# A change to a kernel

A Trainium2 kernel in Tile. Each change is traced through the code before it is run; then its result is given, and at the end why.

## The inputs

From the reference program:

~~~python
D_MODEL = 1024
BATCH = 1
SEQ = 512
DEPTH = 2
CHUNK = 64
Q_BLOCK = 128
CONV_DIM = D_MODEL // 2
CONV_WIDTH = 3
HG_HEADS = 4
HG_DK = 128
HG_DV = (D_MODEL // 2) // HG_HEADS
HG_FDIM = HG_HEADS * HG_DK
HG_WIDTH = HG_HEADS * HG_DV
SB_HEADS = 16
SB_HEAD_DIM = D_MODEL // SB_HEADS
SB_WIDTH = SB_HEADS * SB_HEAD_DIM
D_FF = 4 * D_MODEL
N_EVEN = (DEPTH + 1) // 2
N_ODD = DEPTH // 2
AB_IN = 3 * CONV_DIM + 2 * HG_FDIM + 2 * HG_WIDTH
AB_MIX = CONV_DIM + HG_WIDTH
AB_SPLITS = [CONV_DIM, 2 * CONV_DIM, 3 * CONV_DIM,
             3 * CONV_DIM + HG_FDIM, 3 * CONV_DIM + 2 * HG_FDIM,
             3 * CONV_DIM + 2 * HG_FDIM + HG_WIDTH]
EPS = 1e-6
kernel_name = "hybrid_chunk_causal_conv_hgrn2_stickbreak"
_drawn_inputs = setup_inputs
def setup_inputs(seed: int = 0) -> dict:
    key = jax.random.key(seed)
    ks = jax.random.split(key, 20)
    nrm = lambda k, shape, s: jax.random.normal(k, shape, jnp.float32) * s
    gain = lambda k, shape: 1.0 + 0.02 * jax.random.normal(k, shape, jnp.float32)
    return {
        "x": nrm(ks[0], (BATCH, SEQ, D_MODEL), 1.0),
        "c": nrm(ks[1], (BATCH, D_MODEL), 1.0),
        "ada_w": nrm(ks[2], (DEPTH, D_MODEL, 6 * D_MODEL), 0.5 * D_MODEL ** -0.5),
        "ada_b": nrm(ks[3], (DEPTH, 6 * D_MODEL), 0.02),
        "norm_mix": gain(ks[4], (DEPTH, D_MODEL)),
        "norm_mlp": gain(ks[5], (DEPTH, D_MODEL)),
        "w_in_ab": nrm(ks[6], (N_EVEN, D_MODEL, AB_IN), D_MODEL ** -0.5),
        "conv_w": nrm(ks[7], (N_EVEN, CONV_WIDTH, CONV_DIM), CONV_WIDTH ** -0.5),
        "hg_norm": gain(ks[8], (N_EVEN, HG_WIDTH)),
        "lb_logits": nrm(ks[9], (DEPTH + 1, HG_FDIM), 0.1),
        "w_out_ab": nrm(ks[10], (N_EVEN, AB_MIX, D_MODEL), AB_MIX ** -0.5),
        "w_qkv": nrm(ks[11], (N_ODD, D_MODEL, 3 * SB_WIDTH), D_MODEL ** -0.5),
        "q_norm": gain(ks[12], (N_ODD, SB_HEAD_DIM)),
        "k_norm": gain(ks[13], (N_ODD, SB_HEAD_DIM)),
        "w_out_c": nrm(ks[14], (N_ODD, SB_WIDTH, D_MODEL), SB_WIDTH ** -0.5),
        "mlp_w1": nrm(ks[15], (DEPTH, D_MODEL, D_FF), D_MODEL ** -0.5),
        "mlp_w2": nrm(ks[16], (DEPTH, D_FF, D_MODEL), D_FF ** -0.5),
    }
def setup_inputs(seed=0):
    import zlib
    import numpy as np
    out = dict(_drawn_inputs(seed))
    spreads = {}
    factors = {'norm_mix': 4.766,
     'norm_mlp': 25.162,
     'hg_norm': 178.758,
     'lb_logits': 7.009,
     'q_norm': 200.0,
     'k_norm': 200.0,
     'w_qkv': 8.0,
     'w_out_c': 8.0}
    for name, (base, spread) in spreads.items():
        noise = np.random.default_rng([zlib.crc32(name.encode()), seed]).standard_normal(out[name].shape)
        drawn = base * np.exp(spread * noise) if base else spread * noise
        out[name] = __import__('jax').numpy.asarray(drawn.astype(out[name].dtype))
    for name, factor in factors.items():
        out[name] = (out[name] * factor).astype(out[name].dtype)
    return out
~~~

## The kernel

This version passes the check below. Parts that the changes do not touch are left out, as marked.

~~~python
import heapq
import math
import numpy as np
import concourse.bass as bass
from concourse import mybir
F32 = mybir.dt.float32
F32R = mybir.dt.float32r
PAT = mybir.dt.bfloat16
BF16 = mybir.dt.bfloat16
I32 = mybir.dt.int32
U8 = mybir.dt.uint8
AF = mybir.ActivationFunctionType
ALU = mybir.AluOpType
PSUM = bass.MemoryType.PSUM
P = 128
T = 512
NT = 8
EPS = 1e-6
RK = -1024.0 / 27.0
RN = -2.0
# ... lines 21 to 31 stand in the diff
    c[:, C_ID:C_ID + P] = np.eye(P)
    c[:, C_O32:C_O32 + 32] = 1.0 / 128
    for j in range(2):
        c[64 * j:64 * j + 64, C_HS + 16 * j:C_HS + 16 * j + 16] = 1.0 / 64
        c[j:4:2, C_SEL4 + 64 * j:C_SEL4 + 64 * j + 64] = 1.0
    for g in range(4):
        c[32 * g, C_SEL + g * P:C_SEL + g * P + 64] = 1.0
        c[32 * g + 16, C_SEL + g * P + 64:C_SEL + (g + 1) * P] = 1.0
    s = np.arange(P)[:, None]
    t = np.arange(P)[None, :]
    for i in range(7):
        m = 1 << i
        full = (s // (2 * m) == t // (2 * m)) & (s % (2 * m) < m)
        c[:, C_LVL + 64 * i:C_LVL + 64 * (i + 1)] = full[:, np.arange(P) % (2 * m) >= m]
    return c
class Handle:
    def __init__(self, ring=None, t=None):
        self.ring, self.t, self.root, self.birth = ring, t, self, None
        self.writer, self.readers, self.users, self.end = None, [], 0, 0.0
    def parts(self, n=2):
        return [Part(self) for _ in range(n)]
# ... lines 53 to 58 left out
class Ring:
    def __init__(self, make, n):
        self.make, self.slots, self.at, self.gate = make, [None] * n, 0, None
    def new(self):
        return Handle(self)
# ... lines 64 to 67 left out
class Graph:
# ... lines 69 to 71 left out
    def op(self, eng, dur, fn, r=(), w=(), prio=1, at=-9.0, lat=None, after=()):
        o = Op(eng, dur, fn, prio, at, self.LAT if lat is None else lat)
        deps = list(after)
        for h in r:
            if h.writer is not None:
                deps.append(h.writer)
        for h in w:
            deps += h.readers
            if h.writer is not None:
                deps.append(h.writer)
            elif h.root.birth is not None:
                deps.append(h.root.birth)
            elif h.root.ring is not None:
                o.births.append(h.root)
                h.root.birth = o
        for h in r:
            h.readers.append(o)
# ... lines 89 to 94 left out
        self.ops.append(o)
        return o
    def wait(self, o, deps):
        for d in dict.fromkeys(deps):
            if d is not o:
                d.succ.append(o)
# ... lines 101 to 117 left out
    def run(self):
        free, cands, left = self.free, {}, len(self.ops)
        for i, o in enumerate(self.ops):
            o.seq = i
            if not o.pending:
                cands.setdefault(o.eng, []).append(o)
        while left:
# ... lines 125 to 147 left out
            for d in o.succ:
                d.ready = max(d.ready, end + (o.lat if d.eng != o.eng else self.SELF if o.eng != "PE" else 0.0))
                d.pending -= 1
                if not d.pending:
                    cands.setdefault(d.eng, []).append(d)
# ... lines 153 to 157 left out
def trunk(tc, x_d, c_d, rep_d, small_d, const_d, ada_d, ws_d, win_d, wv_d, woab_d, w1_d, w2_d, wqk_d, wvc_d, woc_d, out_d):
# ... lines 159 to 167 left out
    x = [base.tile([P, T], F32, name=f"x{i}", tag=f"x{i}") for i in range(NT)]
# ... lines 169 to 183 left out
    H = halves()
    TN = 2.0
    FULL = slice(0, 512)
# ... lines 187 to 190 left out
    def split_w(raw, of=None):
        new = lambda n, tag: of[0].tile([P, 1024], F32R, name=n, tag=tag) if of else wp.tile([P, 1024], F32R, name=n, tag=n, bufs=4)
        hi, lo = [new(n, of and of[1 + i]) for i, n in enumerate(("whi", "wlo"))]
# ... lines 194 to 196 left out
    def load_w(src, of=None):
# ... lines 198 to 203 left out
    def ks(k):
        return slice(k * P, (k + 1) * P)
    def split(t_, hi, lo, sl=FULL):
        act.copy(hi[:, sl], t_[:, sl])
        dve.tensor_tensor(lo[:, sl], t_[:, sl], hi[:, sl].bitcast(F32), op=ALU.subtract)
    def rsqrt(ms, m, c, y):
        dve.tensor_scalar(m, ms, EPS, None, op0=ALU.add)
        rsqrt_of(m, c, y)
    def rsqrt_of(m, c, y):
        dve.tensor_scalar(y.bitcast(I32), m.bitcast(I32), -0.5, 1597463007.0, op0=ALU.mult, op1=ALU.add)
        dve.tensor_tensor(c, y, y, op=ALU.mult)
        dve.tensor_tensor(c, c, m, op=ALU.mult)
        dve.scalar_tensor_tensor(c, c, -10.0 / 3, c, op0=ALU.add, op1=ALU.mult)
        dve.scalar_tensor_tensor(y, c, 5.0, y, op0=ALU.add, op1=ALU.mult)
        dve.tensor_tensor(c, y, y, op=ALU.mult)
        dve.tensor_tensor(c, c, m, op=ALU.mult)
        dve.scalar_tensor_tensor(y, c, -64.0 / 3, y, op0=ALU.add, op1=ALU.mult)
# ... lines 221 to 226 left out
        act.activation(y, a, AF.Exp, scale=-0.5, bias=ls_b)
        rsqrt_step(ms, a, y)
    def rsqrt_step(ms, a, y):
        dve.scalar_tensor_tensor(a, ms, EPS, y, op0=ALU.add, op1=ALU.mult)
        dve.tensor_tensor(a, a, y, op=ALU.mult)
        dve.scalar_tensor_tensor(y, a, -3.0, y, op0=ALU.add, op1=ALU.mult)
    def log_exp_tables():
        tc.keep_in_program_order(act.preload_act_table_set("natural_log_exp_and_others"))
    adap_s = ExitStack()
    adap = pool("adap", stack=adap_s)
    mx_s = ExitStack()
    mp = pool("mix", stack=mx_s)
    mps_s = ExitStack()
    mps = pool("mps", PSUM, mps_s)
    def acc():
        return mps.tile([P, T], F32, name="acc", tag="acc", bufs=4)
    def lv():
        return mps.tile([P, T], F32, name="lv", tag="lv", bufs=2)
    def misc():
        return mps.tile([P, T], F32, name="misc", tag="misc", bufs=2)
    sacc = [acc() for _ in range(4)] + [lv() for _ in range(2)]
    msp = [misc()[:, :256] for _ in range(2)]
    sacc += [misc() for _ in range(2)]
    cb = adap.tile([P, 1024], F32, name="cb")
    start_s = ExitStack()
    start_s.enter_context(tc.manual_schedule(engines={mybir.EngineType.PE, mybir.EngineType.DVE, mybir.EngineType.Activation,
                                                      mybir.EngineType.SP}))
    dve.memset(eps_b, LS * EPS)
    dve.memset(ls_b, 0.5 * math.log(LS))
    dve.memset(ones, 1.0 / 1024)
    zeros = mp.tile([P, 256], BF16, name="zeros")
    dve.memset(zeros, 0.0)
    log_exp_tables()
    c8 = mp.tile([8, P], F32, name="c8")
    s8 = mp.tile([P, P], F32, name="s8", tag="T256")
    rep8 = mp.tile([P, 1024], F32, name="rep8", tag="Ft")
    dve.memset(s8, 0.0)
    pool_e.memset(rep8, 0.0)
    lg = [small[:, S_LB + 4 * r:S_LB + 4 * r + 4] for r in range(3)]
    mx, ex, rs = lb[:, 8:12], base.tile([P, 12], F32, name="lbe"), lb[:, 4:8]
    gain = adap.tile([P, 32], F32, name="gain")
    adb = adap.tile([P, 96], F32, name="adb")
    def prepare_columns():
        dve.tensor_scalar(gain, small[:, S_NMIX:S_NMIX + 32], 1.0 / RN, None, op0=ALU.mult)
        dve.tensor_copy(adb, small[:, S_ADAB:S_ADAB + 96])
        for l in range(2):
            for v in (SCALE1, SCALE2):
                c = adb[:, l * 48 + v * 8:l * 48 + v * 8 + 8]
                dve.tensor_scalar(c, c, 1.0, None, op0=ALU.add)
# ... lines 276 to 280 left out
    def lower_bound_end():
        dve.tensor_tensor(rs, ex[:, 0:4], ex[:, 4:8], op=ALU.add)
        dve.tensor_tensor(rs, rs, ex[:, 8:12], op=ALU.add)
        dve.reciprocal(rs, rs)
        dve.tensor_tensor(lb[:, 0:4], ex[:, 0:4], rs, op=ALU.mult)
        dve.tensor_scalar(lb[:, 4:8], lb[:, 0:4], -1.0, 1.0, op0=ALU.mult, op1=ALU.add)
# ... lines 287 to 292 left out
    def ada_dot(l, v, f, raw):
        scr = adap.tile([P, 1024], BF16, name="ascr", tag="ascr", bufs=1)
        col = l * 48 + v * 8 + f
        dve.tensor_tensor_reduce(out=scr, in0=raw, in1=cb, scale=1.0, scalar=0.0, op0=ALU.mult, op1=ALU.add,
# ... lines 297 to 299 left out
    def ada_done(l, v, f0, f1):
        c0, c1 = l * 48 + v * 8 + f0, l * 48 + v * 8 + f1
        if v in (SCALE1, SCALE2):
# ... lines 303 to 305 left out
            dve.tensor_tensor(gsc[:, o0:o1], modr[:, c0:c1], adb[:, c0:c1], op=ALU.add)
            dve.tensor_tensor(gsc[:, o0:o1], gsc[:, o0:o1], gain[:, g + f0:g + f1], op=ALU.mult)
        else:
            dve.tensor_tensor(modc[:, c0:c1], modr[:, c0:c1], adb[:, c0:c1], op=ALU.add)
# ... lines 310 to 313 left out
    for l, v in ((0, GATE1), (0, SCALE2), (0, SHIFT2), (0, GATE2), (1, SCALE1), (1, SHIFT1), (1, GATE1), (1, SCALE2),
                 (1, SHIFT2), (1, GATE2)):
        for f in range(8):
            todo.append((l, v, f))
    def background(n):
        for _ in range(min(n, len(todo))):
# ... lines 320 to 323 left out
    hT = [None] * NT
    def new_h():
        for i in range(NT):
            hT[i] = (base.tile([P, T], F32R, name=f"hh{i}", tag=f"hh{i}"), base.tile([P, T], F32R, name=f"hl{i}", tag=f"hl{i}"))
    def h_tile(i, y, sl, l, which, ysl):
# ... lines 329 to 332 left out
        act.activation(hT[i][0][:, sl], t_[:, sl], AF.Identity, bias=sh)
        dve.scalar_tensor_tensor(hT[i][1][:, sl], t_[:, sl], sh, hT[i][0][:, sl].bitcast(F32), op0=ALU.add, op1=ALU.subtract)
    class Norm:
# ... lines 336 to 338 left out
        def add(self, o, sl):
            hs = [h for h in H if sl.start <= h.start < sl.stop]
            if o not in self.direct and not self.begun.intersection(h.start for h in hs):
# ... lines 342 to 344 left out
                act.activation(self.acc[:, sl], x[o][:, sl], AF.Square)
                return
            q = base.tile([P, T], F32, name="nsq", tag="nsq", bufs=2)
            act.activation(q[:, sl], x[o][:, sl], AF.Square)
# ... lines 349 to 351 left out
            else:
                dve.tensor_tensor(self.acc[:, sl], self.acc[:, sl], q[:, sl], op=ALU.add)
        def finish(self, ps, hf):
            sl = H[hf]
            parts = [self.acc] + [self.sq[o, sl.start] for o in self.direct]
            for i, q in enumerate(parts):
                pe.matmul(ps, ones, q[:, sl], start=(i == 0), stop=(i == len(parts) - 1))
            a = base.tile([P, 256], F32, name="na", tag="na")
            y = base.tile([P, 256], F32, name="ny", tag="ny", bufs=2)
            rsqrt_act(ps, a, y)
            for i in range(NT):
                h_tile(i, y, sl, self.l, self.which, slice(0, 256))
    def x_add(o, ps, sl, l, v):
        dve.scalar_tensor_tensor(x[o][:, sl], ps, mcol(l, v, o), x[o][:, sl], op0=ALU.mult, op1=ALU.add)
    new_h()
    def start():
        S = Graph(0.1, SP=1.65, ACT=1.9, DVE=0.95)
        H_ = Handle
        def on(eng, us, fn, r=(), w=(), prio=0, **kw):
            return S.op(eng, us, fn, r, w, prio, **kw)
        def on_dve(n, *a, **kw):
            return on("DVE", dve_us(n), *a, **kw)
        def on_act(n, *a, psum=False, column=False, **kw):
# ... lines 375 to 384 stand in the diff
        nts = Ring(lambda k: base.tile([P, T], F32, name="nt", tag="nt", bufs=2), 2)
        ews, ws = {}, {}
        def load_e(v, f):
            h = ews[v, f] = er[v].new()
            loads.append(load(1.46, lambda: h.t, ada_d[0, v, f], h))
        def load_s(f, src=None):
            h = ws[f] = raws.new()
            loads.append(load(1.46, lambda: h.t, ws_d[f] if src is None else src, h))
        for what in ORDER0.split():
            if what == "c":
                loads.append(load(0.05, c8, c_d, hc))
            elif what == "r":
# ... lines 397 to 404 stand in the diff
                load_e(SCALE1 if what[0] == "a" else SHIFT1, int(what[1]))
        load_s(8, wv_d[0])
        loads.append(load(0.46, cons, const_d[:, :C_KEEP], H_()))
        order = [on("PE", us, lambda: pe.matmul(sacc[5][:, :256], zeros[:, :P], zeros, start=True, stop=True), (), (), 9, at=t0)
                 for t0, us, n in WARM for _ in range(n)]
        on_act(128, lambda: act.activation(s8[0:8], c8, AF.Exp, scale=-1.0), (hc,), (hs8,), -1)
        on("DVE", 1.3, lambda: (dve.tensor_scalar(s8[0:8], s8[0:8], 1.0, None, op0=ALU.add), dve.reciprocal(s8[0:8], s8[0:8]),
                                dve.tensor_tensor(s8[0:8], s8[0:8], c8, op=ALU.mult)), (hc,), (hs8,), -1)
        hcb, hps = H_().parts(), [H_() for _ in range(8)]
        for j in range(2):
            on("PE", 1.3 - 0.45 * j, lambda j=j: [pe.matmul(sacc[j][:, ks(k)], rep8[:, ks(4 * j + k)], s8, start=(k == 0), stop=(k == 3),
                                                  skip_group_check=True) for k in range(4)], (hs8, hrep), (hps[j],))
            if j == 0:
                on_act(T, lambda: act.copy(cb[:, :T], sacc[0]), (hps[0],), (hcb[0],), psum=True, at=CB0)
            else:
                on_dve(T, lambda: dve.tensor_copy(cb[:, T:], sacc[1]), (hps[1],), (hcb[1],))
        hcol = H_()
        on_dve(300, prepare_columns, (hsm,), (hcol,), 3)
        hlb = H_()
        on("DVE", 0.6, lower_bound, (hsm,), (hlb,), 3, at=30.0)
# ... lines 425 to 452 stand in the diff
        for hf, sl in enumerate(H):
            on_act(256, lambda hf=hf, sl=sl: act.activation(a0[:, sl], msp[hf], AF.Ln, scale=LS, bias=eps_b), (hm[hf],), (ha[hf],),
                   psum=True, column=True)
            on_act(256, lambda sl=sl: act.activation(y0[:, sl], a0[:, sl], AF.Exp, scale=-0.5, bias=ls_b), (ha[hf],), (hy[hf],),
                   column=True)
            on_dve(1140, lambda hf=hf, sl=sl: rsqrt_step(msp[hf], a0[:, sl], y0[:, sl]), (hm[hf],), (ha[hf], hy[hf]),
                   hf)
        for k in range(NT):
            hsc, hsh = H_(), H_()
            for v, h in ((SCALE1, hsc), (SHIFT1, hsh)):
                e = ews[v, k]
                on_dve(1024, lambda v=v, e=e, k=k: ada_dot(0, v, k, e.t), (e, *hcb), (h,), 1)
            on_dve(8, lambda k=k: dve.scalar_tensor_tensor(gsc[:, k:k + 1], modr[:, 8 + k:9 + k], adb[:, 8 + k:9 + k], gain[:, k:k + 1],
                                                           op0=ALU.add, op1=ALU.mult), (hcol,), (hsc,), -1)
            on_dve(8, lambda k=k: dve.tensor_tensor(modc[:, k:k + 1], modr[:, k:k + 1], adb[:, k:k + 1], op=ALU.add), (hcol,), (hsh,), -1)
            t_, hh_, hl_ = nts.new(), [H_() for _ in range(2)], [H_() for _ in range(2)]
            tp_ = t_.parts()
            cuts = [(hf, sl, (hf,)) for hf, sl in enumerate(H)] if k < NHALF else [(0, FULL, (0, 1))]
            for hf, sl, fs in cuts:
# ... lines 472 to 478 stand in the diff
                hT[k][1], t_.t, modc[:, k:k + 1], hT[k][0].bitcast(F32), op0=ALU.add, op1=ALU.subtract),
                (hsh, *tp_, *hh_), hl_, 0)
            w = weights_of(S, on_act, on_dve, ws[k], whis.new(), wlos.new())
            for n, (wi, hi_) in enumerate(((0, 0), (1, 0), (0, 1))):
                h = hl_ if hi_ else hh_
                if k == NT - 1:
                    break
                for hf, sl, fs in cuts if not hi_ else [(0, FULL, (0, 1))]:
                    order.append(on("PE", 8 * 0.000417 * (sl.stop - sl.start), lambda k=k, wi=wi, hi_=hi_, sl=sl, w=w: [pe.matmul(
                        sacc[j][:, sl], w[wi].t[:, ks(j)], hT[k][hi_][:, sl], start=(k == 0 and wi == 0 and hi_ == 0 and sl.start == 0),
                        stop=False, skip_group_check=True) for j in range(8)], (w[wi], *[h[f] for f in fs]), hps, 1))
            else:
                continue
            for j in range(8):
                order.append(on("PE", 0.64, lambda k=k, j=j, w=w: [pe.matmul(
                    sacc[j], w[wi].t[:, ks(j)], hT[k][hi_], start=False, stop=(hi_ == 1), skip_group_check=True)
                    for wi, hi_ in ((0, 0), (1, 0), (0, 1))], (*w, *hh_, *hl_), (hps[j],), 1))
        wv0 = weights_of(S, on_act, on_dve, ws[8], whis.new(), wlos.new())
        S.chain(order)
        S.chain(loads)
        S.run()
        return wv0[0].t, wv0[1].t
    def weights_of(S, on_act, on_dve, raw, hi, lo):
        on_act(1024, lambda: act.copy(hi.t, raw.t), (raw,), (hi,), 1)
        on_dve(1024, lambda: dve.tensor_tensor(lo.t, raw.t, hi.t.bitcast(F32), op=ALU.subtract), (raw, hi), (lo,), 1)
        return hi, lo
    wv0 = start()
    start_s.close()
    late_constants()
    order_s = ExitStack()
    order_s.enter_context(tc.manual_schedule(engines={mybir.EngineType.PE}))
    clk, heap, count = [0.0], [], [0]
    def later(delay, fn):
# ... lines 512 to 533 left out
    def do_hf(ps, F_, j, h):
        act.activation(F_[:, j], ps, AF.Sigmoid)
        dve.tensor_scalar(F_[:, j], F_[:, j], lb[:, 4 + h:5 + h], lb[:, h:h + 1], op0=ALU.mult, op1=ALU.add)
# ... lines 537 to 540 left out
    act.copy(Qt[:, 0], sacc[0])
    dve.tensor_copy(Qt[:, 1], sacc[1])
    for j in range(2):
        do_hf(sacc[2 + j], Ft, j, j)
    F2 = mp.tile([P, 2, T], F32, name="F2", tag="F2")
    Q2 = mp.tile([P, 2, T], F32, name="Q2", tag="Q2")
    for j in range(2):
        do_hf(sacc[4 + j], F2, j, 2 + j)
    for j in range(2):
        act.copy(Q2[:, j], sacc[6 + j])
    vt = [mp.tile([P, T], F32, name=f"vt{t}", tag=f"vt{t}") for t in range(4)]
    def v_g():
        vps = [acc() for _ in range(4)]
        w = wv0
        for c in range(4):
            for kk in range(2):
                k = 2 * c + kk
                for t in range(4):
                    wc = slice(kk * T, (kk + 1) * T)
                    hh, hl = hT[k][0][:, ks(t)], hT[k][1][:, ks(t)]
                    pe.matmul(vps[t], hh, w[0][:, wc], start=(k == 0), stop=False)
                    pe.matmul(vps[t], hh, w[1][:, wc], start=False, stop=False)
                    pe.matmul(vps[t], hl, w[0][:, wc], start=False, stop=(k == NT - 1))
# ... lines 564 to 569 left out
    def lin(i, use, *args):
        ps = acc()
        w = load_w(win_d[i])
        for k in range(NT):
            mm3(ps, w, ks(k), hT[k], FULL, k == 0, k == NT - 1)
# ... lines 575 to 577 left out
    def hgrn_pair(hp, F_, Q_):
# ... lines 579 to 582 left out
        dve.tensor_scalar(k1, f1, -1.0, 1.0, op0=ALU.mult, op1=ALU.add)
# ... lines 584 to 591 left out
        yield STEPS[hp][0]
        for j in range(2):
            ps = lv()
            for c in range(4):
                pe.matmul(ps[:, ks(c)], K_[:, j, ks(c)], Q_[:, j, ks(c)], start=True, stop=True)
# ... lines 597 to 599 left out
        def level(i, m):
# ... lines 601 to 611 left out
            for j in range(2):
                for c in range(4):
                    qs = Q_[:, j, ks(c)].rearrange("p (n two m) -> p n two m", two=2, m=m)[:, :, 1, :]
                    o_ = ps[:, (4 * j + c) * 64:(4 * j + c + 1) * 64].rearrange("p (n m) -> p n m", m=m)
                    pe.matmul(o_, K_[:, j, ks(c)], qs, start=True, stop=True)
# ... lines 617 to 621 left out
        def levels01():
            for j in range(2):
                ps = lv()
                for c in range(4):
                    pe.matmul(ps[:, ks(c)], K_[:, j, ks(c)], q01[j][:, c].rearrange("p a b -> p (a b)"), start=True, stop=True)
# ... lines 627 to 634 left out
        for i in range(1, 9):
# ... lines 636 to 649 left out
            yield STEPS[hp][i]
            if i == 1:
                levels01()
                continue
            if i == 7:
                A2 = [mp.tile([P, 768], F32, name=f"A2{j}", tag=f"A2{j}") for j in range(2)]
            if i < 7:
                level(i, m)
                continue
            for j in range(2):
                ps = lv()
                if i == 7:
                    for c in range(2):
                        pe.matmul(ps[:, ks(c)], K_[:, j, ks(2 * c)], Q_[:, j, ks(2 * c + 1)], start=True, stop=True)
                    act.copy(A2[j][:, 0:256], ps[:, 0:256])
                else:
                    for c in range(2):
                        pe.matmul(ps[:, c * 256:(c + 1) * 256], K_[:, j, ks(c)], Q_[:, j, 256:512], start=True, stop=True)
                    act.copy(A2[j][:, 256:768], ps)
                clk[0] += 0.43 if i == 7 else 0.86
        yield STEPS[hp][9]
        for j in range(2):
            h = 2 * hp + j
            po = misc()
            vh = [vt[c][:, ks(h)] for c in range(4)]
            seq = []
            for c in range(4):
                seq.append((po[:, ks(c)], vh[c], A[:, j, ks(c)]))
            for c in range(2):
                seq.append((po[:, ks(2 * c + 1)], vh[2 * c], A2[j][:, ks(c)]))
            for c in range(2):
                seq.append((po[:, 256:512], vh[c], A2[j][:, 256 + c * 256:512 + c * 256]))
            for n_, (o_, l_, r_) in enumerate(seq):
                pe.matmul(o_, l_, r_, start=(n_ == 0), stop=(n_ == len(seq) - 1), skip_group_check=True)
# ... lines 684 to 687 left out
    y = [None] * NT
    def o_norm():
        yield 2.0
        rows = misc()
        for h in range(4):
            q = base.tile([P, T], F32, name="nsq", tag="nsq", bufs=2)
            act.activation(q, osb[h], AF.Square)
# ... lines 695 to 703 left out
        for h in range(4):
            bc = misc()
            pe.matmul(bc, sel[:, ks(h)], ehl[:, 0], start=True, stop=False)
            pe.matmul(bc, sel[:, ks(h)], ehl[:, 1], start=False, stop=True)
# ... lines 708 to 725 left out
    def conv(i):
        p3 = []
        for r in range(3):
            yield from lin(4 + 3 * i + r, p3.append)
# ... lines 730 to 733 left out
            elif r == 1:
# ... lines 735 to 739 left out
                dve.scalar_tensor_tensor(cv, u[:, 1:T + 1], cw[1], cv, op0=ALU.mult, op1=ALU.add)
                dve.scalar_tensor_tensor(cv, u[:, 0:T], cw[0], cv, op0=ALU.mult, op1=ALU.add)
# ... lines 742 to 752 left out
    order = (4, 5, 6, 7, 0, 1, 2, 3)
    def proj(os, w, sl):
        ps = [acc()[:, :sl.stop - sl.start] for _ in os]
        for part in (order[:4], order[4:]):
            for i, o in enumerate(os):
                for k in part:
                    mm3(ps[i], w[i], ks(k), y[k], sl, k == order[0], k == order[-1])
                    yield 0.00125 * (sl.stop - sl.start)
        for i, o in enumerate(os):
            x_add(o, ps[i], sl, 0, GATE1)
            nrm.add(o, sl)
    HALVED = (4, 5, 6, 7)
    PLACES = {5: (mp, "F2", "Q2"), 6: (mp, "Ft", "Kt")}
    run(proj((0, 1, 2), [load_w(woab_d[o]) for o in (0, 1, 2)], FULL))
    for o in range(3, HALVED[0]):
        run(proj((o,), [load_w(woab_d[o])], FULL))
    ws = {o: load_w(woab_d[o], PLACES.get(o)) for o in HALVED}
    for hf in range(2):
        for o in HALVED:
            run(proj((o,), [ws[o]], H[hf]))
        if hf == 0:
            new_h()
            later(TN, lambda: nrm.finish(misc()[:, :256], 0))
# ... lines 776 to 784 left out
    def mlp(l, last, hp, head):
        hid = [None] * 16
        def relu2(j, ps):
# ... lines 788 to 791 left out
            act.activation(s_, r, AF.Square)
            split(s_, *hid[j])
        nrm = Norm(1, 0, (5, 6, 7)) if not last else None
        for hb in range(2):
# ... lines 796 to 798 left out
            for j in range(j0, 16):
                w = load_w(w1_d[l, hb * 16 + j])
                ps = acc()
                for k in range(NT):
                    mm3(ps, w, ks(k), hT[k], FULL, k == 0, k == NT - 1)
# ... lines 804 to 807 left out
            for o in range(8 if hb == 0 else 5):
                ps = acc()
                for c in range(2):
                    w = load_w(w2_d[l, hb, o, c])
                    for k in range(8):
                        mm3(ps, w, ks(k), hk[c * 8 + k], FULL, c == 0 and k == 0, c == 1 and k == 7)
                x_add(o, ps, FULL, l, GATE2)
                if hb == 1:
                    if last:
                        sync.dma_start(out_d[o], x[o])
                    else:
                        nrm.add(o, FULL)
# ... lines 820 to 824 left out
        for o in range(5, 8):
            w = load_w(w2_d[l, 1, o, 0])
            for hf in range(2):
                banks[bank[0] % 8] = o, hf
                ps[o, hf] = acc(256)
                for k in range(8):
                    mm3(ps[o, hf], w, ks(k), hk[k], H[hf], k == 0, False)
        return nrm, ps, banks, hk[8:], [load_w(w2_d[l, 1, o, 1]) for o in range(5, 8)]
    def mlp_head(l, nin, hp):
# ... lines 834 to 837 left out
        def head(hf):
            ps = [acc(256) for _ in range(3)]
            for k in range(NT):
                for j in range(3):
                    mm3(ps[j], w[j], ks(k), hT[k], H[hf], k == 0, k == NT - 1)
                yield 0.96
            for j in range(3):
# ... lines 845 to 847 left out
                act.activation(s_[:, H[hf]], r[:, :256], AF.Square)
                split(s_, *hid[j], H[hf])
# ... lines 850 to 859 left out
    order_s.enter_context(tc.manual_schedule(engines={mybir.EngineType.PE, mybir.EngineType.DVE, mybir.EngineType.Activation,
# ... lines 861 to 865 left out
    def bank_ring(bs):
        r = Ring(lambda k: pp.tile([P, T], F32, name=f"b{bs[k]}", tag=f"b{bs[k]}"), len(bs))
        for k, b in enumerate(bs):
# ... lines 869 to 871 left out
    tail = {k: Handle(t=t_) for k, t_ in ps_t.items()}
# ... lines 873 to 875 left out
    w_tail = [(Handle(t=hi), Handle(t=lo)) for hi, lo in w_t]
# ... lines 877 to 879 left out
    def in_ap(shape, dt, name, n=1):
        r = ring(lambda: ap, shape, dt, name, n)
        ap_rings.append(r)
# ... lines 883 to 885 left out
    def one_tile(ts, i):
        r = Ring(lambda k: ts[i], 1)
        ap_rings.append(r)
# ... lines 889 to 893 left out
    rrs = [in_ap([P, 16], F32, f"r{i}", n) for i, n in enumerate((2, 1, 3, 3))]
    yts = in_ap([P, 16], F32R, "yt", 2)
    xh = {(o, hf): Handle() for o in range(NT) for hf in range(2)}
    new_h()
    def h_parts(tiles):
        ps = [(hi.parts(), lo.parts()) for hi, lo in tiles]
        return [[(hi[hf], lo[hf]) for hi, lo in ps] for hf in range(2)]
    hh = h_parts([[Handle(t=t_) for t_ in hl] for hl in hT])
    def on_act(n, fn, r, w, prio=1, psum=False, column=False, **kw):
        return G.op("ACT", act_us(n, psum, column), fn, r, w, prio, **kw)
    def on_dve(n, fn, r, w, prio=1, **kw):
        return G.op("DVE", dve_us(n), fn, r, w, prio, **kw)
    def on_pe(dur, fn, r, w, prio=0, **kw):
        return G.op("PE", dur, fn, r, w, prio, **kw)
    kg, hkg = base.tile([P, 1], F32, name="kg"), Handle()
# ... lines 909 to 911 left out
    on_dve(100, k_gain, (), (hkg,), 1)
    UNITS = ((1, 0), (2,), (3,))
    def spans_of(i):
        spans, off = [], 0
        for i, b in enumerate(UNITS[i]):
            spans.append((b, off, off + i, P * (b + 1)))
# ... lines 918 to 920 left out
    def open_attention():
# ... lines 922 to 925 left out
        pat, at = ap.tile([P, 2568], PAT, name="pat"), 0
        pool_e.memset(pat, 0.0)
        for i in range(3):
            spans, nn, nw = spans_of(i)
            pats.append(pat[:, at:at + 2 * nw])
# ... lines 931 to 937 left out
    loads = []
    def weights(src, of=None):
        raw, hi, lo = raws.new(), (of or whis).new(), (of or wlos).new()
        loads.append(G.op("SP", 1.5, lambda: sync.dma_start(raw.t, src), (), (raw,), 1, lat=2.1))
        after = () if of is None else [q.writer for q in QQ[7]]
        on_act(1024, lambda: act.copy(hi.t, raw.t), (raw,), (hi,), 1, after=after)
        on_dve(1024, lambda: dve.tensor_tensor(lo.t, raw.t, hi.t.bitcast(F32), op=ALU.subtract), (raw, hi), (lo,), 1)
# ... lines 945 to 950 left out
    class NormTasks:
        def __init__(self, direct, acc=None, begun=()):
            self.direct, self.acc, self.sq, self.begun = direct, (acc or ring(base, [P, T], F32, "nss").new()).parts(), {}, set(begun)
        def add(self, o, hf):
            sl, acc = H[hf], self.acc[hf]
            if o in self.direct or hf in self.begun:
                q = nsqs.new()
                on_act(256, lambda: act.activation(q.t[:, sl], x[o][:, sl], AF.Square), (xh[o, hf],), (q,), 0)
                if o in self.direct:
                    self.sq[o, hf] = q
                else:
                    on_dve(256, lambda: dve.tensor_tensor(acc.t[:, sl], acc.t[:, sl], q.t[:, sl], op=ALU.add), (q, acc), (acc,), 0)
                return
            self.begun.add(hf)
            on_act(256, lambda: act.activation(acc.t[:, sl], x[o][:, sl], AF.Square), (xh[o, hf],), (acc,), 0)
    def finish(parts, hf, l, which, table, at=-9.0):
        sl, ps, a, y = H[hf], miscs.new(), nass.new(), nys.new()
        for i, q in enumerate(parts):
            on_pe(0.44, lambda i=i, q=q: pe.matmul(ps.t[:, :256], ones, q.t[:, sl], start=(i == 0), stop=(i == len(parts) - 1)),
                  (q,), (ps,), 0, at=at)
        m = lambda: ps.t[:, :256]
        on_act(256, lambda: act.activation(a.t, m(), AF.Ln, scale=LS, bias=eps_b), (ps,), (a,), 0, psum=True, column=True, after=table)
        on_act(256, lambda: act.activation(y.t, a.t, AF.Exp, scale=-0.5, bias=ls_b), (a,), (y,), 0, column=True)
        on_dve(256, lambda: dve.scalar_tensor_tensor(a.t, m(), EPS, y.t, op0=ALU.add, op1=ALU.mult), (ps, y), (a,), 0)
        on_dve(256, lambda: dve.tensor_tensor(a.t, a.t, y.t, op=ALU.mult), (y, a), (a,), 0)
        on_dve(256, lambda: dve.scalar_tensor_tensor(y.t, a.t, -3.0, y.t, op0=ALU.add, op1=ALU.mult), (a, y), (y,), 0)
        for i in range(NT):
            t_, g, sh = nts.new(), l * 16 + which * 8 + i, mcol(l, SHIFT1 if which == 0 else SHIFT2, i)
            hi, lo = hh[hf][i]
            on_dve(310, lambda i=i, t_=t_, g=g: dve.scalar_tensor_tensor(t_.t[:, sl], x[i][:, sl], gsc[:, g:g + 1], y.t,
                   op0=ALU.mult, op1=ALU.mult), (xh[i, hf], y), (t_,), 0)
            on_act(256, lambda t_=t_, sh=sh, hi=hi: act.activation(hi.t[:, sl], t_.t[:, sl], AF.Identity, bias=sh), (t_,), (hi,), 0,
                   column=True)
            on_dve(310, lambda t_=t_, sh=sh, hi=hi, lo=lo: dve.scalar_tensor_tensor(lo.t[:, sl], t_.t[:, sl], sh,
                   hi.t[:, sl].bitcast(F32), op0=ALU.add, op1=ALU.subtract), (t_, hi), (lo,), 0)
    QQ, KK, kraw, sqs, rq, oT, vs = {}, {}, {}, {}, {}, {}, {}
    def q_evict(p, ps, cut, sl):
        n, low = sl.stop - sl.start, slice(T + sl.start, T + sl.stop)
        if sl.start == 0:
            QQ[p] = [stqs.new() for _ in range(2)]
        sq = sqs[p, 0, sl.start] = nsqs.new()
        on_act(n, lambda: act.activation(sq.t[:, sl], cut(ps.t), AF.Square), (ps,), (sq,), 0, psum=True)
        for j in range(2):
            me, other = slice(64 * j, 64 * j + 64), slice(64 - 64 * j, 128 - 64 * j)
            t_ = QQ[p][j]
            on_act(n, lambda me=me, t_=t_: act.copy(t_.t[me, sl], cut(ps.t)[me]), (ps,), (t_,), 0, psum=True)
            on_dve(n, lambda me=me, t_=t_: dve.tensor_tensor(t_.t[me, low], cut(ps.t)[me], t_.t[me, sl].bitcast(F32),
# ... lines 998 to 1001 left out
    def k_evict(p, ps, cut, sl):
        n = sl.stop - sl.start
        if sl.start == 0:
            kraw[p] = kraws.new()
        sq = sqs[p, 1, sl.start] = nsqs.new()
        on_act(n, lambda: act.copy(kraw[p].t[:, sl], cut(ps.t)), (ps,), (kraw[p],), 0, psum=True)
        on_act(n, lambda: act.activation(sq.t[:, sl], cut(ps.t), AF.Square), (ps,), (sq,), 0, psum=True)
    def mean_squares(p, bs, s0):
        if bs[0] == 0:
            rq[p] = [rrs[i].new() for i in range(4)]
        ms, row, col, m = miscs.new(), rows_.new(), miscs.new(), rq[p][0]
        sl, n = slice(P * bs[0], P * bs[-1] + P), P * len(bs)
        for s in range(2):
            on_pe(0.13, lambda s=s, sq=sqs[p, s, s0]: pe.matmul(ms.t[64 + 32 * s:96 + 32 * s, sl], hs, sq.t[:, sl], start=True, stop=True),
                  (sqs[p, s, s0],), (ms,), 0)
        on_act(n, lambda: act.copy(row.t[64:, sl], ms.t[64:, sl]), (ms,), (row,), 0, psum=True)
        def flip():
            for b in bs:
                pe.transpose(col.t[:, 64 * b:64 * b + 64], row.t[64:, ks(b)], ident[64:, 64:])
        on_pe(0.08 * len(bs), flip, (row,), (col,), 0)
        bb = slice(bs[0], bs[-1] + 1)
        on_dve(16, lambda: dve.tensor_scalar(
            m.t.rearrange("p (s b h) -> p s b h", s=2, b=4)[:, :, bb],
            col.t[:, 0:256].rearrange("p (b s h r) -> p s b h r", b=4, s=2, h=2)[:, :, bb, :, 0], EPS, None, op0=ALU.add), (col,), (m,), 1)
    def qk_norm(p):
        m, c, y, ny = rq[p]
        on_dve(1430, lambda: rsqrt_of(m.t, c.t, y.t), (m,), (c, y), 1)
        on_dve(16, lambda: dve.tensor_scalar(ny.t, y.t, -1.0, None, op0=ALU.mult), (y,), (ny,), 1)
        tr, row, bc, r, yt = miscs.new(), krows.new(), miscs.new(), kraw[p], yts.new()
        yb = lambda: y.t[:, 8:16].rearrange("p (b h) -> p b h", h=2)
        yv = lambda: yt.t.rearrange("p (b q h) -> p b q h", q=2, h=2)
        on_dve(16, lambda: dve.tensor_copy(yv()[:, :, 0], yb()), (y,), (yt,), 1)
        on_dve(16, lambda: dve.tensor_tensor(yv()[:, :, 1], yb(), yv()[:, :, 0].bitcast(F32), op=ALU.subtract), (y, yt), (yt,), 1)
        def flip():
            for b in range(4):
                pe.transpose(tr.t[0:4, ks(b)], yt.t[:, 4 * b:4 * b + 4].bitcast(F32), ident)
        on_pe(0.49, flip, (yt,), (tr,), 0)
        on_act(512, lambda: act.copy(row.t, tr.t[0:4]), (tr,), (row,), 1, psum=True)
        on_pe(0.22, lambda: pe.matmul(bc.t, sel4, row.t, start=True, stop=True), (row,), (bc,), 0)
        on_dve(570, lambda: dve.scalar_tensor_tensor(r.t, r.t, kg, bc.t, op0=ALU.mult, op1=ALU.mult), (r, bc, hkg), (r,), 1)
        KK[p] = []
        for j in range(2):
            me, other = slice(64 * j, 64 * j + 64), slice(64 - 64 * j, 128 - 64 * j)
            K_ = stks.new()
            on_act(512, lambda me=me, K_=K_: act.copy(K_.t[me], r.t[me]), (r,), (K_,), 1)
            on_dve(512, lambda me=me, other=other, K_=K_: dve.tensor_tensor(K_.t[other], r.t[me], K_.t[me].bitcast(F32),
                   op=ALU.subtract), (r, K_), (K_,), 1)
            KK[p].append(K_)
    sig = []
    def unit_z(p, i):
        spans, nn, nw = spans_of(i)
        z, om, be = [zts.new() for _ in range(2)], oms[i].new(), bes[i].new()
        K_, Q_, y, ny = KK[p], QQ[p], rq[p][2], rq[p][3]
        def logits(j):
            for b, off, _, n in spans:
                zz, kk = z[j].t[:, off:off + max(256, n)], K_[j].t[:, :max(256, n)]
                pe.matmul(zz, Q_[j].t[:, ks(b)], kk, start=(off == 0), stop=False, skip_group_check=True)
                pe.matmul(zz, Q_[j].t[:, ks(4 + b)], kk, start=False, stop=True, skip_group_check=True)
        for j in range(2):
            on_pe(sum(2 * max(256, n) * 0.00042 for _, _, _, n in spans), lambda j=j: logits(j), (K_[j], Q_[j]), (z[j], om, be), 0)
        for out, sc in ((om, ny), (be, y)):
            for j in range(2):
                for b, off, to, n in spans:
                    c, o0 = 2 * b + j, j * nw + to
                    sig.append(on_act(n, lambda out=out, sc=sc, j=j, off=off, n=n, c=c, o0=o0: act.activation(
                        out.t[:, o0:o0 + n], z[j].t[:, off:off + n], AF.Sigmoid, scale=sc.t[:, c:c + 1]), (z[j], sc), (out,), 2, psum=True, column=True))
        s_ = lambda: om.t[:, ::-1]
        on_dve(2 * nw, lambda: dve.tensor_tensor_scan(s_(), s_(), pats[i][:, ::-1], 0.0, op0=ALU.mult, op1=ALU.max), (om,), (om,), 2)
        w_ = lambda: be.t[:, :2 * nw - 1]
        on_dve(2 * nw, lambda: dve.tensor_tensor(w_(), w_(), om.t[:, 1:2 * nw], op=ALU.mult), (om, be), (be,), 2)
        return om, be
    def unit_t(be, i):
        spans, nn, nw = spans_of(i)
        for j in range(2):
            tp = zts.new()
            def flip(j=j, tp=tp):
                for b, off, to, n in spans:
                    for c in range(b + 1):
                        o_ = off + P * c
                        w0 = j * nw + to + P * c
                        pe.transpose(tp.t[:, o_:o_ + P], be.t[:, w0:w0 + P], ident)
            on_pe(nn * 0.0009, flip, (be,), (tp,), 0)
            on_act(nn, lambda j=j, tp=tp: act.copy(be.t[:, j * nn:(j + 1) * nn], tp.t[:, :nn]), (tp,), (be,), 2, psum=True)
    def unit_a(be, p, i):
        spans, nn, _ = spans_of(i)
        t0, nt = P * min(UNITS[i]), P * len(UNITS[i])
        po, v, vh = miscs.new(), vs[p // 2], 2 * (p % 2)
        if i == 0:
            oT[p] = list(zip(*[oTs.new().parts() for _ in range(2)]))
        oh, ol = oT[p][0 if t0 < 256 else 1]
        def products():
            first = [True, True]
            for b, off, _, n in spans:
                for c in range(b + 1):
                    for j in range(2):
                        orow = slice(64 * j, 64 * j + 64)
                        hcol = slice((vh + j) * 64, (vh + j + 1) * 64)
                        w0 = j * nn + off + P * c
                        pe.matmul(po.t[orow, P * b - t0:P * (b + 1) - t0], v.t[:, c, hcol], be.t[:, w0:w0 + P],
                                  start=first[j], stop=(c == b), skip_group_check=True)
# ... lines 1102 to 1104 left out
        on_act(nt, lambda: act.copy(oh.t[:, ts], po.t[:, :nt]), (po,), (oh,), 2, psum=True)
        on_dve(nt, lambda: dve.tensor_tensor(ol.t[:, ts], po.t[:, :nt], oh.t[:, ts].bitcast(F32), op=ALU.subtract), (po, oh), (ol,), 2)
    whole, half = lambda t_: t_, lambda t_: t_[:, :256]
    def qk_stream(p):
        ops = []
        for s in range(2):
            w, ps = weights(wqk_d[p, s]), accs.new()
            ops += [mm3h(ps, whole, w, ks(k), (hh[0][k], hh[1][k]), FULL, k == 0, k == NT - 1, T) for k in range(NT)]
            (k_evict if s else q_evict)(p, ps, whole, FULL)
# ... lines 1114 to 1116 left out
    def v_stream(g):
        vs[g] = v = vrs.new()
        w, ops, h = [weights(wvc_d[g, c]) for c in range(2)], [], hh
        for t2 in range(2):
            ps = accs.new()
            for tt in range(2):
                t = 2 * t2 + tt
                for k in range(NT):
                    def fn(t=t, t2=t2, tt=tt, k=k, ps=ps):
                        o_ = ps.t[:, tt * 256:(tt + 1) * 256]
                        wc = slice((k % 4) * 256, (k % 4 + 1) * 256)
                        h_, l_ = [a.t[:, ks(t)] for a in h[t2][k]]
                        wh, wl = w[k // 4][0].t[:, wc], w[k // 4][1].t[:, wc]
                        pe.matmul(o_, h_, wh, start=(k == 0 and tt == 0), stop=False, skip_group_check=True)
                        pe.matmul(o_, h_, wl, start=False, stop=False, skip_group_check=True)
                        pe.matmul(o_, l_, wh, start=False, stop=(k == NT - 1), skip_group_check=True)
                    ops.append(on_pe(0.34, fn, w[k // 4] + h[t2][k], (ps,), 1))
            on_act(T, lambda t2=t2, ps=ps: act.copy(v.t[:, 2 * t2:2 * t2 + 2], ps.t.rearrange("p (a b) -> p a b", a=2)),
# ... lines 1135 to 1137 left out
    def wout(part, hf, w, norm=None):
        pairs, sl, ops = PARTS[part], FULL if hf is None else H[hf], []
        n = sl.stop - sl.start
        for o in range(8):
            ps = (zts if hf else accs).new()
            for i, p in enumerate(pairs):
# ... lines 1144 to 1146 left out
                ops.append(mm3h(ps, lambda t_: t_[:, :n], w[c], ks(r), oT[p] if hf is None else oT[p][hf:hf + 1], sl, i == 0, i == len(pairs) - 1, n))
            xs = tuple(xh[o, f] for f in ((0, 1) if hf is None else (hf,)))
            on_dve(n + 60, lambda o=o, ps=ps: x_add(o, ps.t[:, :n], sl, 1, GATE1), (ps,) + xs, xs, 0)
            if norm is not None:
                norm.add(o, hf)
        return ops
    def by_half(hf, n):
        return [(k, s) for k in range(NT) for s in range(n)] if hf == 0 else [(k, s) for s in range(n) for k in range(NT)]
    nt_ = NormTasks(nin.direct, Handle(t=nin.acc), range(2))
    hid = [tuple(Handle(t=t_) for t_ in hl) for hl in hk_t]
    order = []
    for hf in range(2):
        for o in range(5, 8):
            order += [mm3h(tail[o, hf], whole, w_tail[o - 5], ks(k), (hid[k],), H[hf], False, k == 7, 256) for k in range(8)]
# ... lines 1161 to 1168 left out
    for hf in range(2):
# ... lines 1170 to 1192 left out
    for hf in range(2):
# ... lines 1194 to 1212 left out
    for hf, sl in enumerate(H):
# ... lines 1214 to 1229 left out
    _, ps, _, hk, ws = mlp(1, True, h1, [(a.t, b.t) for a, b in hid])
    for hf in range(2):
# ... lines 1232 to 1242 left out
def layout(i):
# ... lines 1244 to 1266 left out
    order = [24, 25, 26, 27]
# ... lines 1268 to 1272 left out
    A["w1"] = np.stack([_tiles(f["mlp_w1"][l]) for l in range(2)])
    w2 = f["mlp_w2"].reshape(2, 2, 2, 8, P, 8, P)
# ... lines 1275 to 1284 left out
def kernel(**inputs):
# ... lines 1286 to 1291 left out
    for name, a in A.items():
        arrays[f"in_{name}"] = a
        args.append(nc.dram_tensor(f"in_{name}", a.shape, F32, kind="ExternalInput").ap())
# ... lines 1295 to 1300 left out
~~~

## The check

Each version is built for the chip and then run in the instruction-level simulator with its race detector on. The run must end, and the outputs must be finite and agree with the reference within bounds. A version can fail by a data race, a semaphore race, a deadlock, NaN or inf, wrong values, a read of memory that it has not written, or a refusal by the build. The simulator fills memory that was never written with NaN and refuses most reads of bytes that still belong to an earlier tile. Tile gives a tile its slot at its first write; tiles of one tag take their slots in the order in which the code first writes them, while other ready work may be reordered; a deadlock over slots is found when the kernel is built.

## Change 1, to the kernel above

~~~diff
--- before.py
+++ after.py
@@ -21,11 +21,11 @@
 S_NMIX, S_NMLP, S_ADAB, S_CONV, S_HGN, S_LB, S_QN, S_KN, S_END = 0, 16, 32, 128, 140, 144, 156, 157, 158
 C_ID, C_O32, C_HS, C_SEL4, C_KEEP = 0, 128, 160, 192, 320
 C_SEL, C_LVL, C_END = 320, 832, 1280
-ORDER0 = "x0 c x1 x2 r x3 s x4 x5 x6 x7 a0 b0 w0 a1 b1 w1 a2 b2 w2 a3 b3 w3 a4 b4 w4 a5 b5 w5 a6 b6 w6 a7 b7 w7"
-CB0 = 8.8
+ORDER0 = "c x0 x1 r x2 x3 x4 x5 x6 x7 s a0 b0 w0 X0 X1 X2 X3 X4 X5 X6 X7 a1 b1 w1 a2 b2 w2 a3 b3 w3 a4 b4 w4 a5 b5 w5 a6 b6 w6 a7 b7 w7"
+CB0 = 0.0
 NSQ, NHALF, WARM = 7, 1, ((1.0, 0.213, 19), (8.0, 0.107, 6), (11.0, 0.107, 12))
 PARTS = ((0, 1), (2, 3, 4), (5, 6, 7))
-STEPS = ((5.5, 7.0, 3.4, 2.5, 2.5, 2.5, 2.5, 2.5, 2.5, 2.5), (3.4, 7.0, 3.4, 2.5, 2.5, 2.5, 2.5, 2.5, 2.5, 2.5))
+STEPS = ((4.5, 7.0, 3.4, 2.5, 2.2, 2.5, 3.5, 2.5, 2.2, 2.5), (3.4, 8.5, 2.8, 2.5, 2.5, 2.8, 2.5, 2.5, 2.5, 2.5))
 SHIFT1, SCALE1, GATE1, SHIFT2, SCALE2, GATE2 = range(6)
 def constants():
     c = np.zeros((P, C_END), np.float32)
@@ -375,10 +375,10 @@
             return on("ACT", act_us(n, psum, column), *a, **kw)
         def load(us, tile_, src, h, eng=sync, **kw):
             return on("SP", us, lambda: eng.dma_start(tile_() if callable(tile_) else tile_, src), (), (h,), lat=0.95, **kw)
-        hx, hc, hs8, hrep, hsm = [H_() for _ in range(NT)], H_(), H_(), H_(), H_()
+        hx, hc, hs8, hrep, hsm = [H_().parts() for _ in range(NT)], H_(), H_(), H_(), H_()
         loads = []
-        def load_x(i):
-            loads.append(load(0.73, x[i], x_d[i], hx[i]))
+        def load_x(i, hf):
+            loads.append(load(0.46, x[i][:, H[hf]], x_d[i][:, H[hf]], hx[i][hf]))
         raws, whis, wlos = [Ring(lambda k, n=n, dt=dt, b=b: wp.tile([P, 1024], dt, name=n, tag=n, bufs=b), b)
                             for n, dt, b in (("raw", F32, 3), ("whi", F32R, 4), ("wlo", F32R, 4))]
         er = {v: Ring(lambda k, v=v: mp.tile([P, 1024], F32, name="eraw", tag=f"y{2 * k + (v == SHIFT1)}"), 2) for v in (SCALE1, SHIFT1)}
@@ -397,8 +397,8 @@
                 loads.append(load(0.3, rep8[0:8], rep_d, hrep))
             elif what == "s":
                 loads.append(load(0.25, small, small_d, hsm))
-            elif what[0] == "x":
-                load_x(int(what[1]))
+            elif what[0] in "xX":
+                load_x(int(what[1]), int(what[0] == "X"))
             elif what[0] == "w":
                 load_s(int(what[1]))
             else:
@@ -425,28 +425,30 @@
         on("ACT", 0.2, lambda: act.activation(ex, ex, AF.Exp), (), (hlb,), 3)
         on("DVE", 0.8, lower_bound_end, (), (hlb,), 3)
         sqa = base.tile([P, T], F32, name="nss", tag="nss")
-        hsq = H_(t=sqa)
+        hsq = H_(t=sqa).parts()
         sqs = Ring(lambda k: base.tile([P, T], F32, name="nsq", tag="nsq", bufs=2), 2)
         sq_tags = Ring(lambda k: mp.tile([P, T], F32, name="sqt", tag=f"vt{k}") if k < 4 else
                        mp.tile([P, 2, T], F32, name="sqt", tag=("F2", "Q2", "A", "Kt")[k - 4])[:, 0], 8)
-        parts = []
-        for i in range(NT):
-            if i == 0:
-                on_act(T, lambda: act.activation(sqa, x[0], AF.Square), (hx[0],), (hsq,))
-            elif i < NSQ:
-                q = sq_tags.new()
-                on_act(T, lambda i=i, q=q: act.activation(q.t, x[i], AF.Square), (hx[i],), (q,), -1)
-                on_dve(T, lambda q=q: dve.tensor_tensor(sqa, sqa, q.t, op=ALU.add), (q, hsq), (hsq,), -1)
-            else:
-                q = sqs.new()
-                on_act(T, lambda i=i, q=q: act.activation(q.t, x[i], AF.Square), (hx[i],), (q,), -1)
-                parts.append(q)
-        parts.append(hsq)
+        qs = [None] + [sq_tags.new() if i < NSQ else sqs.new() for i in range(1, NT)]
         hm = [H_() for _ in range(2)]
-        for n, q in enumerate(parts):
-            for hf, sl in enumerate(H):
+        for hf, sl in enumerate(H):
+            parts = []
+            for i in range(NT):
+                if i == 0:
+                    on_act(256, lambda sl=sl: act.activation(sqa[:, sl], x[0][:, sl], AF.Square), (hx[0][hf],), (hsq[hf],), hf)
+                    continue
+                if hf == 0:
+                    qs[i] = (qs[i], qs[i].parts())
+                q, qp = qs[i]
+                on_act(256, lambda i=i, q=q, sl=sl: act.activation(q.t[:, sl], x[i][:, sl], AF.Square), (hx[i][hf],), (qp[hf],), -1 + hf)
+                if i < NSQ:
+                    on_dve(256, lambda q=q, sl=sl: dve.tensor_tensor(sqa[:, sl], sqa[:, sl], q.t[:, sl], op=ALU.add), (qp[hf], hsq[hf]), (hsq[hf],), -1 + hf)
+                else:
+                    parts.append((q, qp[hf]))
+            parts.append((Handle(t=sqa), hsq[hf]))
+            for n, (q, h) in enumerate(parts):
                 on("PE", 0.43, lambda n=n, q=q, hf=hf, sl=sl: pe.matmul(msp[hf], ones, q.t[:, sl], start=(n == 0),
-                                                                          stop=(n == len(parts) - 1)), (q,), (hm[hf],))
+                                                                      stop=(n == len(parts) - 1)), (h,), (hm[hf],))
         a0 = mp.tile([P, T], F32, name="a0", tag="u0")
         y0 = mp.tile([P, 2, T], F32, name="y0", tag="Qt")[:, 0]
         ha, hy = [H_() for _ in range(2)], [H_() for _ in range(2)]
@@ -472,7 +474,7 @@
                 n = sl.stop - sl.start
                 on_dve(n + 54, lambda k=k, t_=t_, sl=sl: dve.scalar_tensor_tensor(
                     t_.t[:, sl], x[k][:, sl], gsc[:, k:k + 1], y0[:, sl], op0=ALU.mult, op1=ALU.mult),
-                    (hx[k], hsc, *[hy[f] for f in fs]), [tp_[f] for f in fs], -1 if k == 0 and hf == 0 else 0)
+                    (*[hx[k][f] for f in fs], hsc, *[hy[f] for f in fs]), [tp_[f] for f in fs], -1 if k == 0 and hf == 0 else 0)
                 on_act(n, lambda k=k, t_=t_, sl=sl: act.activation(hT[k][0][:, sl], t_.t[:, sl], AF.Identity, bias=modc[:, k:k + 1]),
                        (hsh, *[tp_[f] for f in fs]), [hh_[f] for f in fs], 0, column=True)
             on_dve(T + 54, lambda k=k, t_=t_: dve.scalar_tensor_tensor(
~~~

### Trace

1. The hunks in order.
 - Constants: `ORDER0` now has sixteen half loads, `x0..x7` for columns 0:256 and `X0..X7` for 256:512, with `a0 b0 w0` between the groups. `CB0` goes to 0.0 and `STEPS` changes delays.
 - `hx` becomes pairs of parts, and `load_x(i, hf)` moves half a row.
 - The parser accepts `xX`.
 - The squares, the sums into `sqa` and the matmuls into `msp[hf]` run per half. Tags: nss, nsq, vt0..3, F2, Q2, and misc in PSUM.
 - The first scaling of `x[k]` reads `hx[k][f]` for `f in fs`.

2. Does each half load name the right bytes? `x0` gives `load_x(0, 0)` and writes `x[0][:, H[0]]`. `X7` gives `load_x(7, 1)` and writes `x[7][:, H[1]]`. Each DMA keeps 128 partitions and a 1 KiB run of fp32. The sixteen names cover both halves of all eight tiles. The branches for "c", "r" and "s" come first and none collides with x or X.

3. Do the part handles order the squares? For i=0, the square reads `hx[0][hf]` and writes `hsq[hf]`. For i=1, `qs[1]` becomes `(handle, parts)` at hf=0 and is only unpacked at hf=1. Both squares write parts of one root. The first op in construction order takes `h.root.birth is None` and becomes the birth, and the hf=1 op gets it as a dependency. For i=6 the add still runs since 6 < 7. For i=7 the part goes to `parts`. Every read of `q.t` follows its birth.

4. `parts` is rebound per half, while the matmul lambda reads `len(parts)` when the graph runs. Is `stop` wrong for hf=0? Each half collects i=7 and then `sqa`, so the length is 2 both times. n=0 starts and n=1 stops. The flags are right.

5. Tag use: `sq_tags.new()` is called six times for eight slots and `sqs.new()` once for two. No reuse occurs inside those rings. VectorE and ScalarE operands are SBUF slices of 256 fp32, which is legal.

6. The scaling: for k=0, `cuts` gives `(0, H0, (0,))` and `(1, H1, (1,))`, so each piece waits for its own half load. For k=1..7, fs is (0,1) and both loads are waited for. No stale x is read.

7. Now the PSUM tag misc, which has `bufs=2`. Four tiles use it at the start: `msp = [misc()[:, :256] for _ in range(2)]` and `sacc += [misc() for _ in range(2)]`, so `sacc[6]` and `sacc[7]` must follow `msp[0]` and `msp[1]` into the same two banks. Slots are given at the first write, so both `msp` tiles must be written on PE before `sacc[6]` and `sacc[7]`. Which line demands that?

8. The first main product, for k=0, wi=0, hi_=0, sl=H0, writes `sacc[j][:, sl] ... for j in range(8)`, which includes 6 and 7. Its reads are `w[0]` and `h[0]`, its writes are `hps`, and it is chained behind the warm-up matmuls. `h[0]` descends from `hy[0]` and so from `hm[0]`. Nothing printed names `hm[1]`, and the matmuls into `msp[1]` are not in `order`. The graph's model times therefore decide.

9. Load times on SP, from 1.65, without the gap `self.SELF` that the model adds between chained loads:
 - Summing the durations alone, c ends at 1.70, x0 and x1 at 2.62, r at 2.92, x2..x7 at 5.68, s at 5.93.
 - On the same sums a0 ends at 7.39, b0 at 8.85, w0 at 10.31.
 - On the same sums X0 ends at 10.77 and X7 at 13.99. a1 comes after.
 
 With `lat=0.95`, on these sums, x7 is usable at 6.63, a0 at 8.34, b0 at 9.80, w0 at 11.26 and X7 at 14.94.

10. Half 0: its last square is done near 7.1 and its two matmuls near 8.1. The `Ln`, `Exp` and the 1140-unit `rsqrt_step`, sharing VectorE with the a0 dot, end around 10.8. The k=0 H0 scaling follows, then the b0 dot ends near 12.4, and the Identity on ScalarE gives `h[0]` near 13.1. The copy of w0 to `whi` runs from about 11.3 to 12.3. The warm-up group at 11.0 with 12 × 0.107 ends near 12.3. The first main product is ready near 13.2.

11. Half 1: on these sums X7 is usable at 14.94, its square ends near 15.3, and the n=0 write of `msp[1]` cannot be placed before that. The n=1 product also needs the `sqa` chain over X6. The main product is about 2 µs ahead. `act_us`, `dve_us` and the selection lines in `run` are left out, so these times are estimates. The load durations are printed, though, and w0 and b0 precede all eight X loads.

12. Did the former order leave this open? With whole rows, both halves of every square came together and both `msp` groups were issued about 0.43 apart, before any normalised tile existed. The new order separates the two halves by eight loads plus a0, b0 and w0.

13. The consequence in slots: `msp[0]` takes bank A. The first main product writes `sacc[6]`, which takes free bank B, then `sacc[7]`, which takes bank A once `rsqrt_step(msp[0], ...)` has read it. PE next holds the write of `msp[1]`, which needs a slot of misc. `sacc[6]` and `sacc[7]` are released only after their last accessors, the `act.copy(Q2[:, j], sacc[6 + j])` lines. Those need the H1 products, which need `hy[1]` and hence `msp[1]`. PE is inside `manual_schedule`, so its order stays as emitted. The cycle is closed.

14. Could the case be a mere stall? Had `msp[1]` been written first, `sacc[7]` would only wait for VectorE's read of it. That needs the n=0 and n=1 writes of `msp[1]` before 13.2, against the 14.94 arrival of X7 on these sums.

15. Remaining places: `CB0=0.0` only removes an earliest time; the copy to `cb` still reads `hps[0]`. `STEPS` changes the yields that interleave the pair with the other streams, and Tile still tracks the data. Much of that loop is left out.

16. Weighing: the values, parts and flags hold up. The one strong fault is `sacc[6]` and `sacc[7]` taking both misc slots before `msp[1]` is first written, which would be met as a slot cycle when the kernel is built. The doubt lies in the unseen selection lines and duration functions. The forecast is a deadlock.

Verdict before the run: it deadlocks (chance of passing: 27 in 100).

### Result

The version deadlocked.

~~~text
DeadlockException: Deadlock detected!
Tile u_1461 (needed by I-1462, InstMemset from kernel.py::738) is waiting for a slot of tag 'u' (without tag= or offset=, a tile's tag is its name) of pool 'mix' (bufs=1); all of that tag's slots are held by u_1263.
Tile misc_97 (needed by I-283, InstMatmult from kernel.py::450) is waiting for a slot of tag 'misc' (without tag= or offset=, a tile's tag is its name) of pool 'mps' (bufs=2); all of that tag's slots are held by misc_98, misc_99.
Tile eraw_355 (needed by I-356, InstDMACopy from kernel.py::377) is waiting for a slot of tag 'y3' of pool 'mix' (bufs=1); all of that tag's slots are held by eraw_284.
If the tiles on a line above must be live at the same time, raise bufs= for their tag or give some of them another tag.
  line 1298, in kernel: with _tile.TileContext(nc) as tc:
~~~

## Trying a fix

Step 13 found it: `misc_97` is `msp[1]`, first written by the matmul I-283, while `misc_98` and `misc_99`, `sacc[6]` and `sacc[7]`, hold both slots. The product must follow both statistics; reading `hm[1]` supplies that. The `y3` and `u` lines likely wait behind it.

~~~diff
--- before.py
+++ after.py
@@ -489,5 +489,5 @@
                     order.append(on("PE", 8 * 0.000417 * (sl.stop - sl.start), lambda k=k, wi=wi, hi_=hi_, sl=sl, w=w: [pe.matmul(
                         sacc[j][:, sl], w[wi].t[:, ks(j)], hT[k][hi_][:, sl], start=(k == 0 and wi == 0 and hi_ == 0 and sl.start == 0),
-                        stop=False, skip_group_check=True) for j in range(8)], (w[wi], *[h[f] for f in fs]), hps, 1))
+                        stop=False, skip_group_check=True) for j in range(8)], (w[wi], hm[1], *[h[f] for f in fs]), hps, 1))
             else:
                 continue
~~~

Both `msp` tiles are now written in full on PE before the first main product, so `sacc[6]` and `sacc[7]` wait only for the `Ln` and `rsqrt_step` reads. Those reads need no main product, so no cycle remains there. The half loads stay. The risk is a second fault that the deadlock hid, in the changed `STEPS` order or in left-out lines. A pass is likely. Chance of passing: 82 in 100.

The patched version passed the check.

The pass confirms that reading `hm[1]` breaks the cycle. The patch cures the fault but gives up the overlap of the half-0 product with the wait for half 1. "The product must follow both statistics" holds for the fused list of eight, because the write of `sacc[7]` needs a misc bank that the statistics have finished with. The products into `sacc[0]` to `sacc[6]` need not wait for half 1: with the list split, only `sacc[7]` would have to. Putting both sums in one tile would not change this, since `sacc[7]` would still need that tile's bank. The forecast's "left-out lines" showed no second fault.

## Why change 1 failed

The rule that decides the case is that a tile takes its slot at its first write, and it comes from the check's description. PE keeps its emitted order inside `manual_schedule`, so a write that waits for a slot holds back every PE write behind it.

Before the change no handle ordered the `msp[1]` matmuls before the first product either. What protected these lines was the whole-row loads: the squares of both halves became ready together, likely well before the first normalised tile.

On a chip. The build stops while the instructions are being ordered, so no program exists and nothing reaches a chip.

On a chip. The build stops while the instructions are being ordered, so no program exists and nothing reaches a chip.

The trace in hindsight. Steps 8 to 13 decided it, and they hold.

Step 7 overstates: "both `msp` tiles must be written on PE before `sacc[6]` and `sacc[7]`". With `sacc[6]` in one slot, `msp[1]` could still follow `msp[0]` in the other, as long as it came before `sacc[7]`; the fused list of eight matmuls removes that chance. Step 12 counts "eight loads plus a0, b0 and w0"; from `x7` to `X7` the `s` load also intervenes, twelve loads in all.

The load sums in step 9 recount correctly as durations alone; the gap `self.SELF` that the graph adds between chained loads is not in them. Steps 10, 11 and 14 used estimates because `act_us`, `dve_us` and the selection code are left out; the message settles that order. The patched version writes it down as a dependency, so it no longer rests on the modelled times.

To carry over. When a load order is split so that one half's work can run ahead, check for each tag with fewer slots than tiles that the late half's tile gets its first write before long-lived tiles of the same tag fill the slots. If an early product on the same in-order engine writes those tiles, check whether their release depends on the late half.
